# A change to a kernel

A Trainium2 kernel in Tile. Each change is traced through the code before it is run; then its result is given, and at the end why.

## The inputs

From the reference program:

~~~python
D_MODEL = 1024
BATCH = 1
SEQ = 1024
DEPTH = 2
GRID_W = 64
CTX_LEN = 256
HEAD_DIM = 64
MIX_HEADS = D_MODEL // HEAD_DIM
A_Q_HEADS = MIX_HEADS // 2
A_KV_HEADS = A_Q_HEADS // 4
B_Q_HEADS = MIX_HEADS - A_Q_HEADS
B_KV_HEADS = B_Q_HEADS // 4
WINDOW = 128
BLOCK = 128
NA_ROWS = 8
NA_COLS = 16
NA_QCOLS = 16
NA_KCOLS = NA_QCOLS + NA_COLS
C_HEADS = D_MODEL // (2 * HEAD_DIM)
C_V_DIM = 2 * HEAD_DIM
D_FF = 4 * D_MODEL
ROPE_THETA = 10000.0
EPS = 1e-6
A_QW = A_Q_HEADS * HEAD_DIM
A_KVW = A_KV_HEADS * HEAD_DIM
B_QW = B_Q_HEADS * HEAD_DIM
B_KVW = B_KV_HEADS * HEAD_DIM
EVEN_WIDTHS = (A_QW, A_KVW, A_KVW, B_QW, B_KVW, B_KVW)
EVEN_IN = A_QW + 2 * A_KVW + B_QW + 2 * B_KVW
EVEN_OUT = A_QW + B_QW
C_QKW = C_HEADS * 2 * HEAD_DIM
C_VW = C_HEADS * C_V_DIM
ODD_IN = 2 * C_QKW + C_VW
kernel_name = 'hybrid_dit_window_natten_diffattn'
_drawn_inputs = setup_inputs
def setup_inputs(seed: int = 0) -> dict:
    key = jax.random.key(seed)
    ks = jax.random.split(key, 22)
    n_even = (DEPTH + 1) // 2
    n_odd = DEPTH // 2
    def nrm(k, shape, s):
        return jax.random.normal(k, shape, jnp.float32) * s
    return {
        'x': nrm(ks[0], (BATCH, SEQ, D_MODEL), 1.0),
        'c': nrm(ks[1], (BATCH, D_MODEL), 1.0),
        'ctx': nrm(ks[2], (BATCH, CTX_LEN, D_MODEL), 1.0),
        'c_ctx': nrm(ks[3], (D_MODEL,), 1.0),
        'ada_w': nrm(ks[4], (DEPTH, D_MODEL, 6 * D_MODEL), 0.5 * D_MODEL ** -0.5),
        'ada_b': nrm(ks[5], (DEPTH, 6 * D_MODEL), 0.01),
        'norm1_g': 1.0 + nrm(ks[6], (DEPTH, D_MODEL), 0.05),
        'norm2_g': 1.0 + nrm(ks[7], (DEPTH, D_MODEL), 0.05),
        'even_w_in': nrm(ks[8], (n_even, D_MODEL, EVEN_IN), D_MODEL ** -0.5),
        'even_w_out': nrm(ks[9], (n_even, EVEN_OUT, D_MODEL), EVEN_OUT ** -0.5),
        'a_sink': nrm(ks[10], (n_even, A_Q_HEADS), 0.5),
        'b_rpb': nrm(ks[11], (n_even, B_Q_HEADS, 2 * NA_ROWS - 1, 2 * NA_COLS - 1), 0.1),
        'odd_w_in': nrm(ks[12], (n_odd, D_MODEL, ODD_IN), D_MODEL ** -0.5),
        'odd_w_out': nrm(ks[13], (n_odd, C_VW, D_MODEL), C_VW ** -0.5),
        'lam_q1': nrm(ks[14], (n_odd, HEAD_DIM), 0.1),
        'lam_k1': nrm(ks[15], (n_odd, HEAD_DIM), 0.1),
        'lam_q2': nrm(ks[16], (n_odd, HEAD_DIM), 0.1),
        'lam_k2': nrm(ks[17], (n_odd, HEAD_DIM), 0.1),
        'subln_g': 1.0 + nrm(ks[18], (n_odd, C_V_DIM), 0.05),
        'mlp_w1': nrm(ks[19], (DEPTH, D_MODEL, D_FF), D_MODEL ** -0.5),
        'mlp_w2': nrm(ks[20], (DEPTH, D_FF, D_MODEL), D_FF ** -0.5),
        'final_g': 1.0 + nrm(ks[21], (D_MODEL,), 0.05),
    }
def setup_inputs(seed=0):
    import zlib
    import numpy as np
    out = dict(_drawn_inputs(seed))
    spreads = {}
    factors = {'norm1_g': 6.887,
     'a_sink': 8.0,
     'b_rpb': 8.0,
     'lam_q1': 64.0,
     'lam_k1': 3.922,
     'lam_q2': 4.345,
     'subln_g': 7.004}
    for name, (base, spread) in spreads.items():
        noise = np.random.default_rng([zlib.crc32(name.encode()), seed]).standard_normal(out[name].shape)
        drawn = base * np.exp(spread * noise) if base else spread * noise
        out[name] = jnp.asarray(drawn.astype(out[name].dtype))
    for name, factor in factors.items():
        out[name] = (out[name] * factor).astype(out[name].dtype)
    return out
~~~

## The kernel

This version passes the check below. Parts that the changes do not touch are left out, as marked.

~~~python
import math
from contextlib import ExitStack
import numpy as np
import concourse.bass as bass
import concourse.tile as tile
from concourse import mybir
from concourse.masks import make_identity
from concourse._compat import with_exitstack
F32 = mybir.dt.float32
F32R = mybir.dt.float32r
AF = mybir.ActivationFunctionType
OP = mybir.AluOpType
AX = mybir.AxisListType
PSUM = bass.MemoryType.PSUM
DRAM = bass.MemoryType.DRAM
P = 128
D = 1024
NX = 1024
NC = 256
NT = NX + NC
KC = D // P
NFF = 32
EPS = 1e-6
BIG = 1e30
TILES = [(0, 512), (512, 512), (1024, 256)]
# ... lines 26 to 32 stand in the diff
SKEW2 = 1
COMB = 0
SHUF = [(i + 16) % 32 for i in range(32)]
def f32(ap):
    return ap.bitcast(F32)
class Pool:
    def __init__(self, tc, name, bufs=1, **kw):
        self.bufs = bufs if isinstance(bufs, dict) else {"": bufs}
        kw.setdefault("reuse_waits", "tile")
        if kw.get("space") == DRAM:
            del kw["reuse_waits"]
        self.cm = tc.tile_pool(name=name, bufs=1, **kw)
    def __enter__(self):
        self.pool = self.cm.__enter__()
        return self
    def __exit__(self, *a):
        return self.cm.__exit__(*a)
    def tile(self, shape, dtype, name, tag=None):
        tag = tag or name
        return self.pool.tile(shape, dtype, name=name, tag=tag, bufs=self.bufs.get(tag, self.bufs.get("", 1)))
@with_exitstack
def body(ctx: ExitStack, tc: tile.TileContext, ap):
    nc = tc.nc
    act, dve, pool, pe, sp = nc.scalar, nc.vector, nc.gpsimd, nc.tensor, nc.sync
    const = ctx.enter_context(Pool(tc, "const", 1))
# ... lines 58 to 67 stand in the diff
    ones = const.tile([P, P], F32, name="ones")
    pool.memset(ones, 1.0)
    mhalf = const.tile([P, 8], F32, name="mhalf")
    pool.memset(mhalf, -0.5)
    zero = const.tile([P, 1], F32, name="zero")
    pool.memset(zero, 0.0)
    def col_const(name, shape):
        t = const.tile(shape, F32, name=name)
        sp.dma_start(t, ap[name])
        return t
    cc = col_const("cc", [P, KC, 2])
    adab = col_const("ada_b", [P, 2, 48])
    n1g = col_const("norm1_g", [P, 2, KC])
    n2g = col_const("norm2_g", [P, 2, KC])
    subg = col_const("subln_g", [P, 1])
    sil = const.tile([P, KC, 32], F32, name="sil")
    pool.memset(sil, 0.0)
    se = small.tile([P, KC, 2], F32, name="se")
    act.activation(se, cc, AF.Exp, scale=-1.0)
    dve.tensor_scalar(se, se, 1.0, None, op0=OP.add)
    dve.reciprocal(se, se)
    dve.tensor_tensor(sil[:, :, 0:2], cc, se, op=OP.mult)
# ... lines 90 to 99 stand in the diff
                    "(k p) n -> p k n", p=P
                ),
            )
            for g in range(4):
                pe.matmul(
                    acc[32 * g : 32 * g + 32, :256],
                    lhsT=sil[:, half * 4 + g, :],
                    rhs=w[:, g, :],
                    start=(half == 0),
                    stop=(half == 1),
                    tile_position=(0, 32 * g),
                )
        sb = small.tile([P, 256], F32, name="adas")
        act.copy(sb, acc[:, :256])
        for b in range(2):
            pe.transpose(acc[:, 256 + b * P : 256 + b * P + P], sb[:, b * P : b * P + P], ident)
        red = small.tile([P, 2, 2], F32, name="adar")
        dve.tensor_reduce(
            red,
            acc[:, 256:512].rearrange("p (b g c) -> p b c g", b=2, g=4)[:, :, 0:2, :],
            axis=AX.X,
            op=OP.add,
        )
        dve.tensor_tensor(
            ada[layer][:, 2 * j : 2 * j + 2, :],
            red,
            adab[:, layer, 2 * j : 2 * j + 2].unsqueeze(2).to_broadcast([P, 2, 2]),
            op=OP.add,
        )
    def ada_gs(layer, gs, g, c0):
        dve.scalar_tensor_tensor(
            gs,
            ada[layer][:, c0 : c0 + KC, :],
            1.0,
            g[:, layer, :].unsqueeze(2).to_broadcast([P, KC, 2]),
            op0=OP.add,
# ... lines 136 to 141 stand in the diff
        wl = wp.tile([P, 1024], F32R, name="wl", tag="wl")
        act.copy(wh, st)
        dve.tensor_tensor(wl, st, f32(wh), op=OP.subtract)
        return [w.rearrange("p (a b) -> p a b", b=shape) for w in (wh, wl)]
    def mm3(out, wh, wl, xh, xl, first, last):
        pe.matmul(out, lhsT=wh, rhs=xh, start=first, stop=False)
        pe.matmul(out, lhsT=wh, rhs=xl, start=False, stop=False)
        pe.matmul(out, lhsT=wl, rhs=xh, start=False, stop=last)
    def rstd_cols(ssq, nb):
        m = small.tile([P, 4], F32, name="ms")
        dve.tensor_scalar(m[:, :nb], ssq, 1.0 / D, EPS, op0=OP.mult, op1=OP.add)
# ... lines 153 to 155 left out
    def bcast(r, nb, psp, tag, sbp):
        dg = sbp.tile([P, 4, P], F32, name="dg", tag="tmp")
        for j in range(nb):
            dve.tensor_scalar(dg[:, j, :], ident, r[:, j : j + 1], None, op0=OP.mult)
        ps = psp.tile([P, 512], F32, name="rbp", tag=tag)
# ... lines 161 to 163 left out
        rb = sbp.tile([P, 512], F32, name="rb", tag="rb")
        act.copy(rb[:, : nb * P], ps[:, : nb * P])
        return rb
    def stats(h, w, psp, tag, sbp):
        nb = w // P
        acc = sbp.tile([P, 512], F32, name="sqa", tag="tmp")
        for k in range(KC):
            dst = acc if k == 0 else sbp.tile([P, 512], F32, name="sq", tag="tmp")
            act.activation(dst[:, :w], h[:, k, :w], AF.Square)
            if k:
                dve.tensor_tensor(acc[:, :w], acc[:, :w], dst[:, :w], op=OP.add)
        ps = psp.tile([P, 512], F32, name="sqt", tag=tag)
# ... lines 176 to 182 left out
    def modulate(t, h, rb, gs, layer, s0, y, sbp):
        w = TILES[t][1]
        c = 1 if t == 2 else 0
        yh, yl = y
        for k in range(KC):
            z = sbp.tile([P, 512], F32, name="z", tag="tmp")
            sh = ada[layer][:, s0 + k, c : c + 1]
            dve.scalar_tensor_tensor(
                z[:, :w], h[:, k, :w], gs[:, k, c : c + 1], rb[:, :w], op0=OP.mult, op1=OP.mult
            )
            act.activation(yh[:, k, :w], z[:, :w], AF.Identity, bias=sh)
            dve.scalar_tensor_tensor(
                yl[:, k, :w], z[:, :w], sh, f32(yh[:, k, :w]), op0=OP.add, op1=OP.subtract
            )
    def split(src, w, sbp):
        hi = sbp.tile([P, 512], F32R, name="hi", tag="tmp")
        lo = sbp.tile([P, 512], F32R, name="lo", tag="tmp")
        act.copy(hi[:, :w], src[:, :w])
        dve.tensor_tensor(lo[:, :w], src[:, :w], f32(hi[:, :w]), op=OP.subtract)
        return hi, lo
    def rope(ps, t, scale, tabs, sbp, grid=False):
        a, w = TILES[t]
        q = sbp.tile([P, 512], F32, name="q", tag="tmp")
# ... lines 206 to 216 left out
        cosT, sinT = tabs
        s = sbp.tile([P, 512], F32, name="s", tag="tmp")
        dve.stream_shuffle(s, q, mask=SHUF)
        pool.tensor_tensor(s, s, sinT[:, a : a + w], op=OP.mult)
        dve.tensor_tensor(q, q, cosT[:, a : a + w], op=OP.mult)
        r = sbp.tile([P, 512], F32, name="r", tag="tmp")
        dve.tensor_tensor(r, q, s, op=OP.add)
        return r
    def new_y(pl, t):
        w = TILES[t][1]
        return (
            pl.tile([P, KC, w], F32R, name=f"yh{t}"),
            pl.tile([P, KC, w], F32R, name=f"yl{t}"),
        )
    def proj(psp, W, y, w):
        ps = psp.tile([P, 512], F32, name="pj", tag="mm")
        for k in range(KC):
            mm3(ps[:, :w], W[0][:, k, :], W[1][:, k, :], y[0][:, k, :w], y[1][:, k, :w], k == 0, k == KC - 1)
        return ps
    def vproj(psp, Ws, y, b):
        ps = psp.tile([P, 512], F32, name="pv", tag="mm")
        sl = slice(b * P, b * P + P)
        for k in range(KC):
            wh, wl = (w[:, k % 4, :] for w in Ws[k // 4])
            yh, yl = y[0][:, k, sl], y[1][:, k, sl]
            pe.matmul(ps[:, :256], lhsT=yh, rhs=wh, start=(k == 0), stop=False)
# ... lines 243 to 251 stand in the diff
            for t in tiles:
                w = TILES[t][1]
                for i in range(GRP):
                    ps = proj(psp, W1[i], y[t], w)
                    r = sbp.tile([P, 512], F32, name="r", tag="tmp")
                    act.activation(r[:, :w], ps[:, :w], AF.Relu)
                    s = sbp.tile([P, 512], F32, name="s", tag="tmp")
                    dve.tensor_tensor(s[:, :w], r[:, :w], r[:, :w], op=OP.mult)
                    ah = sbp.tile([P, 512], F32R, name="ah")
                    al = sbp.tile([P, 512], F32R, name="al")
                    act.copy(ah[:, :w], s[:, :w])
                    dve.tensor_tensor(al[:, :w], s[:, :w], f32(ah[:, :w]), op=OP.subtract)
                    a[t, i] = (ah, al)
            for t in tiles:
                w = TILES[t][1]
                c = 1 if t == 2 else 0
                for blk in range(KC):
                    ps = psp.tile([P, 512], F32, name="m2", tag="mm")
                    for i in range(GRP):
                        ah, al = a[t, i]
                        mm3(
                            ps[:, :w],
                            W2[i][0][:, blk, :],
                            W2[i][1][:, blk, :],
                            ah[:, :w],
                            al[:, :w],
                            i == 0,
                            i == GRP - 1,
                        )
                    dve.scalar_tensor_tensor(
                        h[t][:, blk, :w],
                        ps[:, :w],
                        ada[layer][:, 40 + blk, c : c + 1],
                        h[t][:, blk, :w],
# ... lines 286 to 302 stand in the diff
        rb = bcast(r, w // P, psp, "mm", sbp)
        modulate(t, h, rb, gs, layer, s0, y, sbp)
    kst_pool = Pool(tc, "kst", 1)
# ... lines 306 to 322 stand in the diff
                act.activation(junk, xt, AF.Square, accum_out=ssq[:, j : j + 1])
                for half in range(2):
                    ps = ps0.tile([P, 512], F32, name="xtp", tag="aux")
# ... lines 326 to 373 stand in the diff
    with Pool(tc, "p1", {"": 1, "q": 6, "p": 8, "pT": 3, "bt": 5, "bm": 2, "nmask": 1}) as p1, Pool(tc, "ps1", {"sa": 2, "sc": 2, "pt": 2, "pv": 1, "mx": 1}, space=PSUM) as ps1:
        wmask = p1.tile([P, 384], F32, name="wmask")
        sp.dma_start(wmask, ap["wmask"])
        nsink = p1.tile([P, 8], F32, name="nsink")
        sp.dma_start(nsink, ap["a_sink"][:].unsqueeze(0).to_broadcast([P, 8]))
        dve.tensor_scalar(nsink, nsink, -1.0, None, op0=OP.mult)
        vna = p1.tile([P, 4, 4, P], F32, name="vna")
        for m in range(4):
            for rr in range(4):
                sp.dma_start(
# ... lines 384 to 397 stand in the diff
                out.append(two)
            return out
        def unit(g, q, qsel, band, nband, bias, vband, odst):
# ... lines 401 to 404 left out
            for i, hh in enumerate(HEAD_ORDER):
# ... lines 406 to 409 left out
                if band is not None:
                    S = ps1.tile([P, 512], F32, name="sa")
# ... lines 412 to 416 left out
                S = ps1.tile([P, 512], F32, name="sc")
                pe.matmul(S[:, :256], lhsT=qh, rhs=kst[g][:, NX:NT], start=True, stop=False)
                pe.matmul(S[:, :256], lhsT=ql, rhs=kst[g][:, NX:NT], start=False, stop=True)
# ... lines 420 to 447 left out
            pv = ps1.tile([P, 256], F32, name="pvp", tag="pv")
            vs = vband + [vt[:, 8 + j, g * 64 : g * 64 + 64] for j in range(2)]
            for ci, v in enumerate(vs):
                pt = ps1.tile([P, 512], F32, name="pt", tag="pt")
                for i in range(4):
                    pe.transpose(pt[:, i * P : i * P + P], prob[i][:, ci * P : ci * P + P], ident)
                pT = p1.tile([P, 512], F32, name="pT")
                act.copy(pT, pt)
                for s in range(2):
                    pe.matmul(
                        pv[64 * s : 64 * s + 64, :],
                        lhsT=v,
                        rhs=pT[:, 256 * s : 256 * s + 256],
# ... lines 461 to 464 left out
            for c in range(2):
                oh, ol, shp = odst(c)
                src = shp(pv[:, c * P : c * P + P])
                act.copy(oh, src)
                dve.tensor_tensor(ol, src, f32(oh), op=OP.subtract)
        fill = [(0, j) for j in range(8, 24)] + [(1, j) for j in range(24)]
        def filler():
            if fill:
                i, j = fill.pop(0)
                ada_piece(i, j, ps1, "mx")
# ... lines 475 to 492 stand in the diff
                        ada[0][:, 16 + blk, c : c + 1],
                        hc[:, :w],
# ... lines 495 to 504 stand in the diff
                    g,
                    q,
                    lambda x, j=j: x[:, j * P : j * P + P],
# ... lines 508 to 511 left out
                    lambda c, oh=oh, ol=ol, j=j: (
                        oh[:, c, j * P : j * P + P],
                        ol[:, c, j * P : j * P + P],
# ... lines 515 to 517 left out
                filler()
        out_proj0([2])
        for t in range(2):
# ... lines 521 to 527 stand in the diff
                    n = (b1 - b0) * P
                    qc = nb * P - a
                    oh, ol = oc[t, g]
                    unit(
# ... lines 532 to 537 left out
                        [vt[:, b, g * 64 : g * 64 + 64] for b in range(b0, b1)],
                        lambda c, oh=oh, ol=ol, qc=qc: (oh[:, c, qc : qc + P], ol[:, c, qc : qc + P], lambda x: x),
                    )
                    filler()
            nmask = p1.tile([P, 3, 384], F32, name="nmask")
# ... lines 543 to 549 stand in the diff
                    sp.dma_start(bt, ap["rpb"][4 * (g - 2) + hh, :, 4 - 4 * t : 16 - 4 * t, :])
                    rp.append(bt)
                for m in range(4):
                    k3 = kst[g][:, 0:NX].rearrange("p (r c) -> p r c", c=64)
                    c0 = NA_COL0[m]
                    sft = 16 + c0 - 16 * m
                    def bias(hh, m=m, rp=rp, sft=sft, nmask=nmask):
                        bm = p1.tile([P, 12, 32], F32, name="bm")
                        mm = nmask[:, (0 if m == 0 else 2 if m == 3 else 1), :]
                        pool.tensor_tensor(
                            bm,
                            mm.rearrange("p (r c) -> p r c", c=32),
# ... lines 562 to 565 left out
                    oh, ol = oc[t, g]
                    def odst(c, oh=oh, ol=ol, m=m):
                        v = lambda x: x[:, c, :].rearrange("p (i j) -> p i j", j=64)[:, :, 16 * m : 16 * m + 16]
                        return v(oh), v(ol), lambda x: x.rearrange("p (i j) -> p i j", j=16)
# ... lines 570 to 580 left out
            if t == 1:
                while fill:
                    filler()
# ... lines 584 to 596 stand in the diff
    hp.__enter__()
    yp.__enter__()
# ... lines 599 to 631 stand in the diff
                for t in tiles:
                    a, w = TILES[t]
# ... lines 634 to 649 stand in the diff
        ld = p4.tile([P, 2], F32, name="ld")
        for i in range(2):
            dve.tensor_tensor(lv[:, 2 * i, :], lv[:, 2 * i, :], lv[:, 2 * i + 1, :], op=OP.mult)
            dve.tensor_reduce(ld[:, i : i + 1], lv[:, 2 * i, :], axis=AX.X, op=OP.add)
        act.activation(ld, ld, AF.Exp)
        nlam = p4.tile([P, 1], F32, name="nlam")
        dve.tensor_tensor(nlam, ld[:, 1:2], ld[:, 0:1], op=OP.subtract)
        dve.tensor_scalar(nlam, nlam, -LAM_INIT, None, op0=OP.add)
        gcol = p4.tile([P, 1], F32, name="gcol")
        dve.tensor_scalar(gcol, subg, 1.0 - LAM_INIT, None, op0=OP.mult)
        def out_proj_blk(t, blk):
# ... lines 661 to 673 stand in the diff
            pr = []
            for m in range(2):
                p = p4.tile([P, NT], F32, name="p")
                m3 = small.tile([P, 3], F32, name="m3")
                for ci, (c0, cw) in enumerate(((0, 512), (512, 512), (1024, 256))):
                    S = ps4.tile([P, 512], F32, name="s")
                    for n in range(2):
                        pe.matmul(
                            S[:, :cw],
                            lhsT=q[n][:, m, sl],
                            rhs=kt[:, m, c0 : c0 + cw],
# ... lines 685 to 699 left out
                act.activation(p, p, AF.Exp, bias=nm, scale=-1.0, accum_out=s2[:, m : m + 1])
                pr.append(p)
            return sl, s2, pr
        def stage_b(t, hd, v, sl, s2, pr):
            kap = small.tile([P, 1], F32, name="kap")
            dve.reciprocal(kap, s2[:, 1:2])
            dve.scalar_tensor_tensor(kap, kap, nlam, s2[:, 0:1], op0=OP.mult, op1=OP.mult)
            if COMB == 0:
                dve.scalar_tensor_tensor(pr[0], pr[1], kap, pr[0], op0=OP.mult, op1=OP.add)
            elif COMB == 1:
                act.activation(pr[1], pr[1], AF.Copy, scale=kap)
                pool.tensor_tensor(pr[0], pr[0], pr[1], op=OP.add)
            else:
                dve.tensor_scalar(pr[1], pr[1], kap, None, op0=OP.mult)
                pool.tensor_tensor(pr[0], pr[0], pr[1], op=OP.add)
            pv = ps4.tile([P, P], F32, name="pv", tag="pv")
            for c0, cn in ((0, 4), (4, 4), (8, 2)):
                pt = ps4.tile([P, 512], F32, name="pt", tag="pt")
                for j in range(cn):
                    c = c0 + j
                    pe.transpose(pt[:, j * P : j * P + P], pr[0][:, c * P : c * P + P], ident)
                pT = p4.tile([P, 512], F32, name="pT")
                act.copy(pT[:, : cn * P], pt[:, : cn * P])
                for j in range(cn):
                    c = c0 + j
# ... lines 725 to 731 stand in the diff
            act.activation(sq, pv, AF.Square, accum_out=ss)
            e = small.tile([P, 1], F32, name="e")
            dve.tensor_scalar(e, s2[:, 0:1], s2[:, 0:1], EPS, op0=OP.mult, op1=OP.mult)
# ... lines 735 to 737 left out
            o = p4.tile([P, P], F32, name="o")
            dve.tensor_scalar(o, pv, r, None, op0=OP.mult)
            ot = ps4.tile([P, 512], F32, name="ot", tag="pt")
            pe.transpose(ot[:, :P], o, ident)
            oh, ol = oc[t, hd]
            act.activation(oh[:, sl], ot[:, :P], AF.Copy, scale=gcol)
            dve.scalar_tensor_tensor(
                ol[:, sl], ot[:, :P], gcol, f32(oh[:, sl]), op0=OP.mult, op1=OP.subtract
# ... lines 746 to 754 left out
        for t in range(2):
            a = TILES[t][0]
            for hd in range(8):
                oc[t, hd] = tuple(op_.tile([P, 512], F32R, name=n) for n in ("oh", "ol"))
                kt = p4.tile([P, 2, NT], F32R, name="kt")
# ... lines 760 to 775 stand in the diff
                        out_proj_blk(0, hd)
            if t == 1:
                while pending or pend2:
                    push(None)
        for blk in range(KC):
            out_proj_blk(1, blk)
    o_cm.__exit__(None, None, None)
    hp = Pool(tc, "hp1", 1)
# ... lines 784 to 793 stand in the diff
    sp.dma_start(fg, ap["final_g"][:].unsqueeze(0).to_broadcast([P, D]))
    def final(t):
        for j in range(4):
            ss = small.tile([P, 2], F32, name="fss")
            pss = []
            for half in range(2):
                ps = psm.tile([P, 512], F32, name="ft", tag="mm")
                pss.append(ps)
                for k in range(4):
                    pe.transpose(ps[:, k * P : k * P + P], h[t][:, half * 4 + k, j * P : j * P + P], ident)
                sq = p6.tile([P, 512], F32, name="fsq")
                act.activation(sq, ps, AF.Square, accum_out=ss[:, half : half + 1])
            s1 = small.tile([P, 1], F32, name="fs1")
            dve.tensor_tensor(s1, ss[:, 0:1], ss[:, 1:2], op=OP.add)
            r = rstd_cols(s1, 1)
            o = p6.tile([P, D], F32, name="fo")
            for half in range(2):
                sl = slice(half * 512, half * 512 + 512)
# ... lines 812 to 820 stand in the diff
    row = (t // 64).astype(np.float32)
    col = (t % 64).astype(np.float32)
    inv = (np.float32(10000.0) ** (-np.arange(16, dtype=np.float32) / np.float32(16))).astype(np.float32)
# ... lines 824 to 829 left out
    cosT = np.ascontiguousarray(np.tile(cos.T, (2, 1)))
    sinT = np.ascontiguousarray(np.tile((sin * sign).T, (2, 1)))
# ... lines 832 to 835 left out
    for t in range(2):
        for ci, m in enumerate((0, 1, 3)):
# ... lines 838 to 845 left out
    return {"cosT": cosT, "sinT": sinT, "wmask": wmask, "nmask": nmask.reshape(P, 6, 384)}
def _blocks(w):
    k, n = w.shape
# ... lines 849 to 853 left out
def _columns(v, n):
    return np.ascontiguousarray(np.moveaxis(v.reshape(v.shape[:-1] + (n, P)), -1, 0))
def layout(i):
# ... lines 857 to 864 left out
    a = {
        "x": np.ascontiguousarray(np.asarray(i["x"])[0]),
        "ctx": np.ascontiguousarray(np.asarray(i["ctx"])[0]),
        "cc": np.ascontiguousarray(
            np.stack([np.asarray(i["c"])[0], np.asarray(i["c_ctx"])], axis=-1).reshape(KC, P, 2).transpose(1, 0, 2)
# ... lines 870 to 872 left out
        "norm1_g": _columns(np.asarray(i["norm1_g"]), KC),
        "norm2_g": _columns(np.asarray(i["norm2_g"]), KC),
# ... lines 875 to 908 left out
~~~

## The check

Each version is built for the chip and then run in the instruction-level simulator with its race detector on. The run must end, and the outputs must be finite and agree with the reference within bounds. A version can fail by a data race, a semaphore race, a deadlock, NaN or inf, wrong values, a read of memory that it has not written, or a refusal by the build. The simulator fills memory that was never written with NaN and refuses most reads of bytes that still belong to an earlier tile. Tile gives a tile its slot at its first write; tiles of one tag take their slots in the order in which the code first writes them, while other ready work may be reordered; a deadlock over slots is found when the kernel is built.

## Change 1, to the kernel above

~~~diff
--- before.py
+++ after.py
@@ -26,7 +26,9 @@
 LAM_INIT = 0.8 - 0.6 * math.exp(-0.3)
 HEAD_ORDER = (0, 2, 1, 3)
 NA_COL0 = (0, 8, 24, 32)
-XF = 4
+XG = 2
+XS = 1
+WOFF = 300
 MLP_BUFS = {"": 1, "tmp": 4, "ah": 6, "al": 6}
 GRP = 2
 SKEW = 1
@@ -58,10 +60,11 @@
     small = ctx.enter_context(Pool(tc, "small", {"": 5, "adas": 2, "adar": 2}))
     wp = ctx.enter_context(Pool(tc, "w", {"st": 3, "wh": 4, "wl": 4}, side="right"))
     dram = ctx.enter_context(Pool(tc, "dram", 1, space=DRAM))
-    hD = dram.tile([P, KC, NT], F32, name="hD")
-    qD = dram.tile([2, D, NT], F32, name="qD")
-    kD = dram.tile([2, D, NT], F32, name="kD")
-    vD = dram.tile([NT, D], F32, name="vD")
+    hD = [dram.tile([P, KC, w], F32, name=f"hD{t}") for t, (_, w) in enumerate(TILES)]
+    qD0 = [[dram.tile([2, 256, w], F32, name=f"qD{t}{g}") for g in range(4)] for t, (_, w) in enumerate(TILES)]
+    qD1 = [[dram.tile([2, P, w], F32, name=f"rD{t}{i}") for i in range(KC)] for t, (_, w) in enumerate(TILES[:2])]
+    kD = [dram.tile([2, P, NT], F32, name=f"kD{i}") for i in range(KC)]
+    vD = [dram.tile([NT, 256], F32, name=f"vD{i}") for i in range(4)]
     nvD = dram.tile([NX, P], F32, name="nvD")
     ident = const.tile([P, P], F32, name="ident")
     make_identity(nc, ident)
@@ -90,10 +93,10 @@
     ada = [const.tile([P, 48, 2], F32, name=f"ada{i}") for i in range(2)]
     gs1 = [const.tile([P, KC, 2], F32, name=f"gs1_{i}") for i in range(2)]
     gs2 = [const.tile([P, KC, 2], F32, name=f"gs2_{i}") for i in range(2)]
-    def ada_piece(layer, j, psp, tag):
+    def ada_piece(layer, j, psp, tag, wsrc=None):
         acc = psp.tile([P, 512], F32, name="acc", tag=tag)
         for half in range(2):
-            w = wp.tile([P, 4, 256], F32, name="adaw", tag="st")
+            w = (wsrc or wp).tile([P, 4, 256], F32, name="adaw", tag="st")
             sp.dma_start(
                 w,
                 ap["ada_w"][layer, half * 512 : half * 512 + 512, j * 256 : j * 256 + 256].rearrange(
@@ -136,6 +139,9 @@
             op1=OP.mult,
         )
     def wload(src, shape):
+        with tc.high_priority(offset=WOFF):
+            return wload_(src, shape)
+    def wload_(src, shape):
         st = wp.tile([P, 1024], F32, name="wst", tag="st")
         sp.dma_start(st, src)
         wh = wp.tile([P, 1024], F32R, name="wh", tag="wh")
@@ -243,9 +249,9 @@
             pe.matmul(ps[:, :256], lhsT=yh, rhs=wl, start=False, stop=False)
             pe.matmul(ps[:, :256], lhsT=yl, rhs=wh, start=False, stop=(k == KC - 1))
         return ps
-    def mlp(layer, fs, tiles, h, y, psp, sbp):
-        for f0 in range(fs[0], fs[1], GRP):
-            grp = range(f0, f0 + GRP)
+    def mlp(layer, g, tiles, h, y, psp, sbp):
+        if True:
+            grp = range(g * GRP, g * GRP + GRP)
             W1 = [wload(ap["mlp_w1"][layer, f], P) for f in grp]
             W2 = [wload(ap["mlp_w2"][layer, f * P : f * P + P, :], P) for f in grp]
             a = {}
@@ -286,17 +292,30 @@
                         op0=OP.mult,
                         op1=OP.add,
                     )
-    def mlp_phase(layer, first, rest, h, y, psp, sbp, after_first):
+    def mlp_phase(layer, first, rest, h, y, psp, sbp, after):
+        ng = NFF // GRP
+        run = lambda g, tiles: mlp(layer, g, tiles, h, y, psp, sbp)
+        norm = lambda t: norm_mod(layer, t, h[t], gs2[layer], 24, y[t], psp, sbp)
         for t in first:
-            norm_mod(layer, t, h[t], gs2[layer], 24, y[t], psp, sbp)
-        mlp(layer, (0, XF), first, h, y, psp, sbp)
+            norm(t)
+        run(0, first)
         for t in rest:
-            norm_mod(layer, t, h[t], gs2[layer], 24, y[t], psp, sbp)
-        mlp(layer, (0, XF), rest, h, y, psp, sbp)
-        mlp(layer, (XF, NFF - XF), list(first) + list(rest), h, y, psp, sbp)
-        mlp(layer, (NFF - XF, NFF), [0], h, y, psp, sbp)
-        after_first()
-        mlp(layer, (NFF - XF, NFF), [t for t in list(first) + list(rest) if t], h, y, psp, sbp)
+            norm(t)
+        for g in range(1, XS):
+            run(g, first)
+        for g in range(XS):
+            run(g, rest)
+        for g in range(XS, ng - XG):
+            run(g, first + rest)
+        for g in range(ng - XG, ng):
+            run(g, [0])
+        last = sorted(first + rest)[1:]
+        for g in range(ng - XG, ng):
+            run(g, last)
+            if g == ng - XG:
+                after(0)
+        for t in last:
+            after(t)
     def norm_mod(layer, t, h, gs, s0, y, psp, sbp):
         w = TILES[t][1]
         r = stats(h, w, psp, "mm", sbp)
@@ -306,17 +325,19 @@
     kst_p = kst_pool.__enter__()
     kst = [kst_p.tile([P, NT], F32R, name=f"kst{g}") for g in range(4)]
     vt = kst_p.tile([P, 10, 256], F32, name="vt")
-    with Pool(tc, "p0", {"": 1, "tmp": 6}) as p0, Pool(tc, "ps0", {"mm": 6, "aux": 2}, space=PSUM) as ps0:
-        cosT = p0.tile([P, NX], F32, name="cosT")
-        sinT = p0.tile([P, NX], F32, name="sinT")
-        y = [new_y(p0, t) for t in range(3)]
-        hs = []
-        for t, (a, w) in enumerate(TILES):
+    with ExitStack() as es:
+        ps0 = es.enter_context(Pool(tc, "ps0", {"mm": 6, "aux": 2}, space=PSUM))
+        p0 = es.enter_context(Pool(tc, "p0", {"": 1, "tmp": 6}))
+        pa = Pool(tc, "pa", {"": 12})
+        pa.__enter__()
+        y = [None] * 3
+        def load_x(t, stp):
+            a, w = TILES[t]
             nb = w // P
             h = p0.tile([P, KC, 512], F32, name="h", tag="h")
             ssq = small.tile([P, 4], F32, name="ssq")
             for j in range(nb):
-                xt = wp.tile([P, 1024], F32, name="xt", tag="st")
+                xt = stp.tile([P, 1024], F32, name="xt", tag="st")
                 src = ap["ctx"][j * P : j * P + P, :] if t == 2 else ap["x"][a + j * P : a + j * P + P, :]
                 sp.dma_start(xt, src)
                 junk = p0.tile([P, 1024], mybir.dt.bfloat16, name="junk")
@@ -326,48 +347,60 @@
                     for k in range(4):
                         kk = half * 4 + k
                         pe.transpose(ps[:, k * P : k * P + P], xt[:, kk * P : kk * P + P], ident)
-                    dve.tensor_copy(
+                    act.copy(
                         h[:, half * 4 : half * 4 + 4, j * P : j * P + P], ps.rearrange("p (k n) -> p k n", k=4)
                     )
-            sp.dma_start(hD[:, :, a : a + w], h[:, :, :w])
+            sp.dma_start(hD[t], h[:, :, :w])
             r = rstd_cols(ssq[:, :nb], nb)
             rb = bcast(r, nb, ps0, "aux", p0)
-            if t == 0:
-                for j in range(8):
-                    ada_piece(0, j, ps0, "mm")
-                ada_gs(0, gs1[0], n1g, 8)
-                sp.dma_start(cosT, ap["cosT"])
-                sp.dma_start(sinT, ap["sinT"])
+            return h, rb
+        h, rb = load_x(0, pa)
+        y[0] = new_y(p0, 0)
+        cosT = p0.tile([P, NX], F32, name="cosT")
+        sinT = p0.tile([P, NX], F32, name="sinT")
+        for j in range(8):
+            ada_piece(0, j, ps0, "mm", pa)
+        ada_gs(0, gs1[0], n1g, 8)
+        Wk = wload(ap["even_qk"][4], P)
+        modulate(0, h, rb, gs1[0], 0, 0, y[0], p0)
+        sp.dma_start(cosT, ap["cosT"])
+        sp.dma_start(sinT, ap["sinT"])
+        pa.__exit__(None, None, None)
+        p0b = es.enter_context(Pool(tc, "p0b", 1))
+        for t in (2, 1):
+            y[t] = new_y(p0b, t)
+        for t in (1, 2):
+            h, rb = load_x(t, wp)
             modulate(t, h, rb, gs1[0], 0, 0, y[t], p0)
         def store_k(g0, hi, lo, a, w):
             for j in range(2):
                 sp.dma_start(f32(kst[g0 + j])[0:64, a : a + w], f32(hi)[64 * j : 64 * j + 64, :w])
                 sp.dma_start(f32(kst[g0 + j])[64:128, a : a + w], f32(lo)[64 * j : 64 * j + 64, :w])
-        def qk_block(blk, is_k, head0, roped):
-            W = wload(ap["even_qk"][blk], P)
-            for t, (a, w) in enumerate(TILES):
+        def qk_block(blk, is_k, head0, roped, tiles, W=None):
+            W = W or wload(ap["even_qk"][blk], P)
+            for t in tiles:
+                a, w = TILES[t]
                 ps = proj(ps0, W, y[t], w)
                 r = rope(ps, t, 1.0 if is_k else -0.125, (cosT, sinT) if roped else None, p0, not (is_k or roped))
                 hi, lo = split(r, w, p0)
                 if is_k:
                     store_k(head0, hi, lo, a, w)
                 else:
-                    sp.dma_start(qD[0, head0 * 64 : head0 * 64 + P, a : a + w], f32(hi)[:, :w])
-                    sp.dma_start(qD[1, head0 * 64 : head0 * 64 + P, a : a + w], f32(lo)[:, :w])
-        if True:
-            qk_block(4, True, 0, True)
-            qk_block(9, True, 2, False)
-            Ws = [wload(ap["even_v"][i], 256) for i in range(2)]
-            for b in range(10):
-                t = 0 if b < 4 else (1 if b < 8 else 2)
-                ps = vproj(ps0, Ws, y[t], b - TILES[t][0] // P)
-                act.copy(vt[:, b, :], ps[:, :256])
-                if b < 8:
-                    sp.dma_start(nvD[b * P : b * P + P, :], vt[:, b, P : 2 * P])
-            for i in range(4):
-                qk_block(i, False, 2 * i, True)
-            for i in range(4):
-                qk_block(5 + i, False, 8 + 2 * i, False)
+                    r0 = head0 % 4 * 64
+                    for n, x in enumerate((hi, lo)):
+                        sp.dma_start(qD0[t][head0 // 4][n, r0 : r0 + P, :], f32(x)[:, :w])
+        qk_block(4, True, 0, True, range(3), Wk)
+        qk_block(9, True, 2, False, range(3))
+        Ws = [wload(ap["even_v"][i], 256) for i in range(2)]
+        for b in range(10):
+            t = 0 if b < 4 else (1 if b < 8 else 2)
+            ps = vproj(ps0, Ws, y[t], b - TILES[t][0] // P)
+            act.copy(vt[:, b, :], ps[:, :256])
+            if b < 8:
+                sp.dma_start(nvD[b * P : b * P + P, :], vt[:, b, P : 2 * P])
+        for tiles in ((2, 0), (1,)):
+            for i in range(8):
+                qk_block(i if i < 4 else i + 1, False, 2 * i, i < 4, tiles)
     oc = {}
     o_cm = Pool(tc, "o0", {"oh": 5, "ol": 5, "hc": 2}, side="right")
     op_ = o_cm.__enter__()
@@ -384,14 +417,14 @@
                     vna[rr * 32 : rr * 32 + 32, m, :, :],
                     nvD.rearrange("(rg rr c) d -> rr c rg d", rg=4, rr=4)[rr, NA_COL0[m] : NA_COL0[m] + 32, :, :],
                 )
-        def load_q(g, a, w):
+        def load_q(g, tt):
+            w = TILES[tt][1]
             out = []
             for pr in range(2):
                 two = []
                 for n in range(2):
                     t = p1.tile([P, 2, 512], F32R, name="q", tag="q")
-                    r0 = (4 * g + 2 * pr) * 64
-                    src = qD[n, r0 : r0 + P, a : a + w].rearrange("(h d) n -> d h n", d=64)
+                    src = qD0[tt][g][n, pr * P : pr * P + P, :].rearrange("(h d) n -> d h n", d=64)
                     sp.dma_start(f32(t)[0:64, :, :w], src)
                     sp.dma_start(f32(t)[64:128, :, :w], src)
                     two.append(t)
@@ -475,18 +508,18 @@
         def new_o(t, g):
             oc[t, g] = tuple(op_.tile([P, 2, TILES[t][1]], F32R, name=n) for n in ("oh", "ol"))
             return oc[t, g]
-        def out_proj0(tiles):
+        def out_proj0(tiles, tags=("mx",)):
             for blk in range(KC):
                 W = wload(ap["even_w_out"][blk], P)
                 for t in tiles:
                     a, w = TILES[t]
                     c = 1 if t == 2 else 0
                     hc = op_.tile([P, 512], F32, name="hc")
-                    sp.dma_start(hc[:, :w], hD[:, blk, a : a + w])
-                    ps = ps1.tile([P, 512], F32, name="op", tag="mx")
-                    for k in range(KC):
+                    sp.dma_start(hc[:, :w], hD[t][:, blk, :])
+                    ps = ps1.tile([P, 512], F32, name="op", tag=tags[blk % len(tags)])
+                    for k in range(KC - 1, -1, -1):
                         oh, ol = (x[:, k % 2, :] for x in oc[t, k // 2])
-                        mm3(ps[:, :w], W[0][:, k, :], W[1][:, k, :], oh, ol, k == 0, k == KC - 1)
+                        mm3(ps[:, :w], W[0][:, k, :], W[1][:, k, :], oh, ol, k == KC - 1, k == 0)
                     dve.scalar_tensor_tensor(
                         hc[:, :w],
                         ps[:, :w],
@@ -495,10 +528,10 @@
                         op0=OP.mult,
                         op1=OP.add,
                     )
-                    sp.dma_start(hD[:, blk, a : a + w], hc[:, :w])
+                    sp.dma_start(hD[t][:, blk, :], hc[:, :w])
         for g in range(4):
             new_o(2, g)
-            q = load_q(g, NX, NC)
+            q = load_q(g, 2)
             for j in range(2):
                 oh, ol = oc[2, g]
                 unit(
@@ -521,7 +554,7 @@
             a = TILES[t][0]
             for g in range(2):
                 new_o(t, g)
-                q = load_q(g, a, 512)
+                q = load_q(g, t)
                 for nb in range(4 * t, 4 * t + 4):
                     b0, b1 = max(0, nb - 1), min(8, nb + 2)
                     off = (b0 - (nb - 1)) * P
@@ -543,7 +576,7 @@
             sp.dma_start(nmask, ap["nmask"][:, 3 * t : 3 * t + 3, :])
             for g in range(2, 4):
                 new_o(t, g)
-                q = load_q(g, a, 512)
+                q = load_q(g, t)
                 rp = []
                 for hh in range(4):
                     bt = p1.tile([P, 12, 48], F32, name="bt")
@@ -584,13 +617,13 @@
                 ada_gs(0, gs2[0], n2g, 32)
                 ada_gs(1, gs1[1], n1g, 8)
                 ada_gs(1, gs2[1], n2g, 32)
-            out_proj0([t])
+            out_proj0([t], ("mx", "sa", "sc") if t == 1 else ("mx",))
     kst_pool.__exit__(None, None, None)
     o_cm.__exit__(None, None, None)
     def load_h(pl, t):
         a, w = TILES[t]
         x = pl.tile([P, KC, w], F32, name=f"h{t}")
-        sp.dma_start(x, hD[:, :, a : a + w])
+        sp.dma_start(x, hD[t])
         return x
     hp = Pool(tc, "hp", 1)
     yp = Pool(tc, "yp", 1)
@@ -599,33 +632,33 @@
     psm = Pool(tc, "psm", 8, space=PSUM)
     psm.__enter__()
     h = {t: load_h(hp, t) for t in (2, 0, 1)}
-    y = {t: new_y(yp, t) for t in (0, 2, 1)}
     pm = Pool(tc, "pm", MLP_BUFS)
     pm.__enter__()
+    yq = Pool(tc, "yq", 1, side="right")
+    yq.__enter__()
+    y = {t: new_y(yq if t == 1 else yp, t) for t in range(3)}
     yn = {}
     def norm1(t):
         a, w = TILES[t]
-        yn[t] = new_y(yp, t)
+        yn[t] = new_y(yq if t == 1 else yp, t)
         norm_mod(1, t, h[t], gs1[1], 0, yn[t], psm, pm)
         if t < 2:
-            sp.dma_start(hD[:, :, a : a + w], h[t])
-    mlp_phase(0, [0, 2], [1], h, y, psm, pm, lambda: norm1(0))
-    norm1(1)
-    norm1(2)
+            sp.dma_start(hD[t], h[t])
+    mlp_phase(0, [0, 2], [1], h, y, psm, pm, norm1)
     pm.__exit__(None, None, None)
     with Pool(tc, "p3", {"": 1, "tmp": 8}) as p3:
         cosT = p3.tile([P, NX], F32, name="cosT")
         sinT = p3.tile([P, NX], F32, name="sinT")
         sp.dma_start(cosT, ap["cosT"])
         sp.dma_start(sinT, ap["sinT"])
-        for quart in range(4):
+        for quart, blocks in [(q, range(4)) for q in range(4)] + [(q, range(4, 10)) for q in range(4)]:
             Ws = [wload(ap["odd_v"][quart, i], 256) for i in range(2)]
-            for b in range(10):
+            for b in blocks:
                 t = 0 if b < 4 else (1 if b < 8 else 2)
                 ps = vproj(psm, Ws, yn[t], b - TILES[t][0] // P)
                 v = p3.tile([P, 512], F32, name="v", tag="tmp")
                 act.copy(v[:, :256], ps[:, :256])
-                sp.dma_start(vD[b * P : b * P + P, quart * 256 : quart * 256 + 256], v[:, :256])
+                sp.dma_start(vD[quart][b * P : b * P + P, :], v[:, :256])
         for is_k, tiles in ((True, (0, 1, 2)), (False, (0,)), (False, (1,))):
             for i in range(KC):
                 W = wload(ap["odd_qk"][i + (8 if is_k else 0)], P)
@@ -634,16 +667,16 @@
                     ps = proj(psm, W, yn[t], w)
                     r = rope(ps, t, 1.0 if is_k else -0.125, (cosT, sinT), p3)
                     hi, lo = split(r, w, p3)
-                    dst = kD if is_k else qD
-                    sp.dma_start(dst[0, i * P : i * P + P, a : a + w], f32(hi)[:, :w])
-                    sp.dma_start(dst[1, i * P : i * P + P, a : a + w], f32(lo)[:, :w])
+                    for n, x in enumerate((hi, lo)):
+                        sp.dma_start(kD[i][n, :, a : a + w] if is_k else qD1[t][i][n], f32(x)[:, :w])
     psm.__exit__(None, None, None)
+    yq.__exit__(None, None, None)
     yp.__exit__(None, None, None)
     hp.__exit__(None, None, None)
     o_cm = Pool(tc, "o1", {"oh": 12, "ol": 12, "hc": 2}, side="right")
     op_ = o_cm.__enter__()
     oc = {}
-    with Pool(tc, "p4", {"": 1, "kt": 2, "v": 2, "qt": 4, "p": 8, "pT": 4, "sq": 2, "o": 2}) as p4, Pool(tc, "ps4", {"s": 3, "pt": 2, "pv": 2, "mx": 1}, space=PSUM) as ps4:
+    with Pool(tc, "p4", {"": 1, "kt": 2, "v": 2, "qt": 4, "p": 8, "pT": 4, "sq": 2, "o": 2, "pvs": 3}) as p4, Pool(tc, "ps4", {"s": 4, "pt": 2, "pv": 1, "mx": 1}, space=PSUM) as ps4:
         lv = p4.tile([P, 4, 64], F32, name="lv")
         for i, n in enumerate(("lam_q1", "lam_k1", "lam_q2", "lam_k2")):
             sp.dma_start(lv[:, i, :], ap[n][:].unsqueeze(0).to_broadcast([P, 64]))
@@ -661,13 +694,13 @@
             W = wload(ap["odd_w_out"][blk], P)
             a = TILES[t][0]
             hc = op_.tile([P, 512], F32, name="hc")
-            sp.dma_start(hc, hD[:, blk, a : a + 512])
-            ps = ps4.tile([P, 512], F32, name="op", tag="mx")
-            for k in range(KC):
+            sp.dma_start(hc, hD[t][:, blk, :])
+            ps = ps4.tile([P, 512], F32, name="op", tag="mx" if t == 0 else ("mx", "s")[blk % 2])
+            for k in range(KC - 1, -1, -1):
                 oh, ol = oc[t, k]
-                mm3(ps, W[0][:, k, :], W[1][:, k, :], oh, ol, k == 0, k == KC - 1)
+                mm3(ps, W[0][:, k, :], W[1][:, k, :], oh, ol, k == KC - 1, k == 0)
             dve.scalar_tensor_tensor(hc, ps, ada[1][:, 16 + blk, 0:1], hc, op0=OP.mult, op1=OP.add)
-            sp.dma_start(hD[:, blk, a : a + 512], hc)
+            sp.dma_start(hD[t][:, blk, :], hc)
         def stage_a(kt, q, b):
             sl = slice(b * P, b * P + P)
             s2 = small.tile([P, 2], F32, name="s2")
@@ -725,7 +758,9 @@
                     pe.matmul(
                         pv, lhsT=pT[:, j * P : j * P + P], rhs=v[:, c, :], start=(c == 0), stop=(c == 9)
                     )
-            return t, hd, sl, s2, pv
+            pvs = p4.tile([P, P], F32, name="pvs")
+            act.copy(pvs, pv)
+            return t, hd, sl, s2, pvs
         def stage_c(t, hd, sl, s2, pv):
             sq = p4.tile([P, P], F32, name="sq")
             ss = small.tile([P, 1], F32, name="ss")
@@ -760,16 +795,16 @@
                 q = []
                 for n in range(2):
                     qt = p4.tile([P, 2, 512], F32R, name="qt")
-                    src = qD[n, hd * P : hd * P + P, a : a + 512].rearrange("(m d) n -> d m n", d=64)
+                    src = qD1[t][hd][n].rearrange("(m d) n -> d m n", d=64)
                     sp.dma_start(f32(qt)[0:64, :, :], src)
                     sp.dma_start(f32(qt)[64:128, :, :], src)
                     q.append(qt)
                     sp.dma_start(
                         f32(kt)[64 * n : 64 * n + 64, :, :],
-                        kD[n, hd * P : hd * P + P, :].rearrange("(m d) n -> d m n", d=64),
+                        kD[hd][n].rearrange("(m d) n -> d m n", d=64),
                     )
                 v = p4.tile([P, 10, P], F32, name="v")
-                sp.dma_start(v, vD[:, hd * P : hd * P + P].rearrange("(b p) d -> p b d", p=P))
+                sp.dma_start(v, vD[hd // 2][:, hd % 2 * P : hd % 2 * P + P].rearrange("(b p) d -> p b d", p=P))
                 for b in range(4):
                     push((t, hd, v, *stage_a(kt, q, b)))
                     if t == 1 and b == 3:
@@ -784,10 +819,11 @@
     yp = Pool(tc, "yp1", 1)
     psm = Pool(tc, "psm1", 8, space=PSUM)
     pm = Pool(tc, "pm1", MLP_BUFS)
-    for x in (hp, yp, psm, pm):
+    yq = Pool(tc, "yq1", 1, side="right")
+    for x in (hp, yp, psm, pm, yq):
         x.__enter__()
     h = {t: load_h(hp, t) for t in range(2)}
-    y = {t: new_y(yp, t) for t in range(2)}
+    y = {t: new_y(yq if t == 1 else yp, t) for t in range(2)}
     p6 = Pool(tc, "p6", {"": 2, "fg": 1})
     p6.__enter__()
     fg = p6.tile([P, D], F32, name="fg")
@@ -812,9 +848,8 @@
                 dve.scalar_tensor_tensor(o[:, sl], pss[half], r[:, 0:1], fg[:, sl], op0=OP.mult, op1=OP.mult)
             row = TILES[t][0] + j * P
             sp.dma_start(ap["out"][row : row + P, :], o)
-    mlp_phase(1, [0], [1], h, y, psm, pm, lambda: final(0))
-    final(1)
-    for x in (p6, pm, psm, yp, hp):
+    mlp_phase(1, [0], [1], h, y, psm, pm, final)
+    for x in (p6, yq, pm, psm, yp, hp):
         x.__exit__(None, None, None)
 def _constants():
     t = np.arange(NX)
~~~

### Trace

**1. Hunks in order.**
- Constants: `XF` becomes `XG = 2`, `XS = 1`; `WOFF = 300` is new.
- DRAM: `hD`, `qD`, `kD`, `vD` become lists of smaller tiles; `qD` becomes `qD0` and `qD1`.
- `ada_piece` takes `wsrc`; `wload` is wrapped in `tc.high_priority`.
- `mlp` handles one group; `mlp_phase` gets a new schedule and `after(t)`.
- First phase: `pa` (12 slots) and then `p0b` stand above `p0`; `load_x`, an early `Wk`, an `act.copy` evacuation, and Q blocks ordered by tile.
- `load_q` and `out_proj0`: new sources, reversed `k`, PSUM tags `mx`, `sa`, `sc`.
- MLP: `yq` on the right side for tile 1.
- Odd layer: V in two block ranges, `kD`/`qD1` stores, `ps4` with `s` 4 and `pv` 1, and a new SBUF tile `pvs`.
- End: `yq1` and `final` as `after`.

**2. Do the DRAM splits address the same data?** Even Q: i=0 gives block 0, head0 0, so `qD0[t][0]` rows 0..127. i=3 gives head0 6: group 1, r0 = 6%4*64 = 128. i=7 gives block 8, head0 14: group 3, r0 128. The old code paired block 5+i with head 8+2i; i=7 now gives block 8 and head 14, the same pairing. `load_q` reads `qD0[tt][g][n, pr*P : pr*P+P, :]`, and the old row (4g+2pr)*64 is group g, offset 128·pr. Widths are 512, 512, 256, and the store `f32(x)[:, :w]` fills each. Tile order ((2,0),(1,)) covers all three tiles for all eight blocks before any `load_q`.

**3. Odd K, Q, V.** `kD[i][n, :, a : a + w]` is written for t=0,1,2, columns 0..1279, and read whole as `kD[hd][n]`, 128 rows viewed as (m d). `qD1` exists for two tiles only; non-K passes use (0,) and (1,), so index 2 never occurs. V: quart 3, block 9 writes `vD[3][1152:1280, :]`. Head 7 reads `vD[3]` columns 128..255, the old columns 896..1023. Block ranges 0..3 and 4..9 together cover ten blocks for each quart, so no row stays unwritten.

**4. `hD`.** `load_x` writes `hD[t]` whole for t=0,1,2. `out_proj0` reads and rewrites `hD[t][:, blk, :]` for eight blocks. `load_h` reads `hD[t]` of the same shape [P, 8, w]. `norm1` stores tiles 0 and 1; `out_proj_blk` updates those two, and the last `load_h` reads those two. Every read has a same-named earlier write that the dependency tracking sees.

**5. Is each tile's MLP still the full sum?** ng = 16. Phase one: run(0,[0,2]), norm(1), `range(1, 1)` empty, run(0,[1]), g=1..13 on all three, g=14,15 on [0], then g=14 and 15 on [1,2]. Each tile sees 16 groups once. `after(0)` comes after g=14 of `last`; tile 0 ended with group 15 before it. So h[0] is complete, and `yn[0]` takes the slots of y[0] after y[0]'s last read. after(1) and after(2) follow. Phase two has last=[1], and `final(0)`, `final(1)` run once each. All groups of three tiles need 3·2 = 6 `ah` and 6 `al`: exactly the six slots. Four weights per group match four `wh`/`wl`.

**6. Can the pools `pa`, `p0b`, `yq` overlap or break stack order?** `p0` is open below; `pa` exits before `p0b` enters, and the ExitStack closes p0b, p0, ps0. `pa` holds 12·4 KiB = 48 KiB. `p0b` holds y2, 16 KiB, and y1, 32 KiB, also 48 KiB. Previously all y stood in `p0`, so the total is unchanged. `pa` tiles are read by transposes and `ada_piece` matmuls, emitted before its exit; later writers of that space get their ordering from Tile. `yq` moves 32 KiB from left to right, with equal sum. On the right `wp` lies under it and `o0` has exited; `yq` exits before `o1` enters.

**7. Slots in the first phase.** `h` and `rb` have one slot each. load_x(0) fills them, modulate(0) reads them, and only then does the code write load_x(1)'s. The eight `ada_piece` calls need `pa` slots (4 `xt`, 16 `adaw`, 12 slots), and none depends on modulate. `Wk` holds one `wh` slot, the next block one, V two: four in all. No cycle follows. The `wsrc or wp` default leaves the later `filler` calls on `wp`.

**8. Does `high_priority` let a weight copy sit ahead of work that frees its slot?** Tags `st`, `wh`, `wl` are first written in code order, so a later load cannot overtake an earlier one for a slot. Each `st` tile ends after one ACT and one DVE read. The `wh` of group g+1 needs the matmuls of group g, which depend on no later weight. A raised priority changes choice among ready work, and the printed chain has no back edge.

**9. Reversed accumulation.** `mm3(..., k == KC - 1, k == 0)` with k from 7 down to 0: start falls on the first matmul issued and stop on the last. The Trainium skill's PSUM page says the first matmul of a group must clear the written bits; it does. Each `op` tile has its own bank, so no second start meets it. `ps1` uses 2+2+2+1+1 = 8 banks, `ps4` 4+2+1+1 = 8.

**10. `pv` with one slot and `pvs`.** stage_b writes `pv` through ten accumulating matmuls, `act.copy(pvs, pv)` reads it, and the slot frees without stage_c. The copy is a PSUM read by ScalarE into SBUF, legal per the skill's PSUM page. stage_c's `Square` and `tensor_scalar` read `pvs`. With `SKEW2 = 1` about two are alive, against three slots; `push` itself is left out.

**11. Slot cycle in `o1`?** `oh` has 12 slots; oc[1,4] needs oc[0,0] freed, hence all `out_proj_blk(0, ·)`, the last at hd=7 in the code. Those need only oc[0,*], weights, `hc` and tag `mx`, which for t=0 stays alone: `"mx" if t == 0`. Ready work may be reordered, so they run ahead. Had t=0 used `s`, they would queue behind stage_a; they do not. The `s` tag serves only t=1, after all stages.

**12. Space in `p4`.** Bytes: p 40960, kt 20480, v 10240, qt 16384, pT 8192, sq 1024, o 1024, lv 1024, pvs 1536, three small tiles 96: 100960. `o1` 24·2048+4096 = 53248; `wp` 12288+32768 = 45056. Sum 199264. Printed const is near 3744, and small about 5 KiB: near 208100, against about 208 KiB. Some small tags are left out, yet about 4.8 KB remains; it fits on the printed lines.

**13. Weighing.** No fault was found. The riskiest new access is stage_c's read of `pvs` with `pv` cut to one bank, closed by `act.copy(pvs, pv)`. Next is `out_proj_blk`'s PSUM tag, closed by `"mx" if t == 0`. Remaining doubt lies in slot scheduling under raised priorities and the tight space in `p4`. The forecast is that the version passes.

Verdict before the run: it passes the check (chance of passing: 83 in 100).

### Result

The version passed the check.

## Why change 1 passed

A near version deadlocked:

~~~text
DeadlockException: Deadlock detected!
Tile v_23133 (needed by I-23134, InstDMACopy from kernel.py::795) is waiting for a slot of tag 'v' (without tag= or offset=, a tile's tag is its name) of pool 'p4' (bufs=2); all of that tag's slots are held by v_22373, v_22753.
Tile oh_22362 (needed by I-22622, InstActivation from kernel.py::766) is waiting for a slot of tag 'oh' (without tag= or offset=, a tile's tag is its name) of pool 'o1' (bufs=12); all of that tag's slots are held by oh_18144, oh_18427, oh_18772, oh_19117, oh_19462, oh_19807, oh_20152, oh_20497, oh_20842, oh_21222, oh_21602, oh_21982.
[cut]
~~~

From that version to this one (the hunks that bear on the fault; 8 others are left out):

~~~diff
--- before.py
+++ after.py
@@ -667,5 +677,5 @@
     op_ = o_cm.__enter__()
     oc = {}
-    with Pool(tc, "p4", {"": 1, "kt": 2, "v": 2, "qt": 4, "p": 8, "pT": 4, "sq": 2, "o": 2}) as p4, Pool(tc, "ps4", {"s": 4, "pt": 2, "pv": 2}, space=PSUM) as ps4:
+    with Pool(tc, "p4", {"": 1, "kt": 2, "v": 2, "qt": 4, "p": 8, "pT": 4, "sq": 2, "o": 2, "pvs": 3}) as p4, Pool(tc, "ps4", {"s": 4, "pt": 2, "pv": 1, "mx": 1}, space=PSUM) as ps4:
         lv = p4.tile([P, 4, 64], F32, name="lv")
         for i, n in enumerate(("lam_q1", "lam_k1", "lam_q2", "lam_k2")):
@@ -686,5 +696,5 @@
             hc = op_.tile([P, 512], F32, name="hc")
             sp.dma_start(hc, hD[t][:, blk, :])
-            ps = ps4.tile([P, 512], F32, name="op", tag="s")
+            ps = ps4.tile([P, 512], F32, name="op", tag="mx" if t == 0 else ("mx", "s")[blk % 2])
             for k in range(KC - 1, -1, -1):
                 oh, ol = oc[t, k]
@@ -749,5 +759,7 @@
                         pv, lhsT=pT[:, j * P : j * P + P], rhs=v[:, c, :], start=(c == 0), stop=(c == 9)
                     )
-            return t, hd, sl, s2, pv
+            pvs = p4.tile([P, P], F32, name="pvs")
+            act.copy(pvs, pv)
+            return t, hd, sl, s2, pvs
         def stage_c(t, hd, sl, s2, pv):
             sq = p4.tile([P, P], F32, name="sq")
~~~

The riskiest line is the projection of tile 0 inside the odd layer: `tag="mx" if t == 0 else ("mx", "s")[blk % 2]`. `oh` has 12 slots: eight hold `oc[0, 0..7]`, four `oc[1, 0..3]`. `oc[1, 4]` needs the slot of one of `oc[0, *]`, each of which every `out_proj_blk(0, blk)` reads, and the last of these stands at hd=7.

The near version had `tag="s"` there. By the task's rule, tiles of one tag are first written in code order, so those `op` tiles stood behind the `s` tiles of `stage_a` for later heads. Its message fits: I-22622 waits for `oh_22362` with twelve slots held, and I-23134 waits for a third `v`. The id spacing makes `v_22373` and `v_22753` heads 4 and 5 of t=1, `v_23133` head 6. The link between is likely `ot` tiles in `pt` that wait for `oh`, which stalls `stage_b`, the `p` slots and `stage_a`; the message is cut there.

With `mx`, a projection of tile 0 needs only `oc[0, *]`, weights, `hc` and the `mx` bank, none of which a stage holds. `mx` takes a bank from `pv`, keeping 4+2+1+1 = 8, and `act.copy(pvs, pv)` frees the single `pv` slot before `stage_c`. That the `mx` line alone cures the near version is not run.

On a chip. No chip run of this version is shown, and a pass in the simulator leaves that open.

The trace in hindsight. The forecast was right. Step 11 decided it: it counted the twelve `oh` slots, followed `oc[1,4]` to `oc[0,*]`, and said of tag `s` that the projections "would queue behind stage_a"; the near version's message shows the twelve slots held as counted, though its printed part does not name tag `s`. Step 10 adds the single `pv` bank.

One sentence of step 8 is false as written: "Each `st` tile ends after one ACT and one DVE read" holds for the tiles of `wload_`, but tag `st` of `wp` also holds the `xt` tiles of `load_x(t, wp)`, which eight transposes read, and the `adaw` tiles of `filler`, which four matmuls each read. Those reads wait for no later weight, so the conclusion of the step stands. The sums of step 12 recount to 100960, 53248, 45056 and 199264.

Step 10's count of live `pvs` tiles rested on the left-out `push`, and step 12's 5 KiB for `small` was a guess. The pass settles both doubts, the space in `p4` and the raised priorities of `wload`, for this build.

To carry over. When work that frees one tag's slots is emitted late, among stages that wait for those slots, check that its own PSUM tile does not share a tag with those stages, because the tag's first writes keep code order.
